# A change to a kernel

A Trainium2 kernel in Tile. Each change is traced through the code before it is run; then its result is given, and at the end why.

## The inputs

From the reference program:

~~~python
D_MODEL = 1024
BATCH = 1
SEQ = 256
DEPTH = 1
DEC_BATCH = 8
DEC_SEQ = 1
PAST_LEN = 1024
PAGE_SIZE = 128
MIX_WIDTH = D_MODEL
H_RET = 8
D_RET = MIX_WIDTH // (2 * H_RET)
H_ATT = 8
D_HEAD = MIX_WIDTH // (2 * H_ATT)
RET_W = H_RET * D_RET
ATT_W = H_ATT * D_HEAD
H_IDX = 8
D_IDX = 64
TOPK_MAX = 256
N_EXPERTS = 32
TOP_K = 4
D_FF = D_MODEL
SWIGLU_LIMIT = 7.0
SWIGLU_ALPHA = 1.702
ROPE_THETA = 10000.0
EPS = 1e-6
CHUNK = 128
Q_BLOCK = 128
IN_COLS = 4 * RET_W + 3 * ATT_W + H_IDX * D_IDX + D_IDX + H_IDX
kernel_name = 'hymba_retention_dsa_moe_adaln_step'
F32 = jnp.float32
_drawn_inputs = setup_inputs
def setup_inputs(seed: int = 0) -> dict:
    key = jax.random.key(seed)
    ks = jax.random.split(key, 32)
    n_pages = PAST_LEN // PAGE_SIZE
    n_used = DEC_BATCH * n_pages
    n_pool = n_used + n_used // 4
    def nrm(k, shape, scale):
        return jax.random.normal(k, shape, F32) * scale
    page_table = jax.random.permutation(ks[0], n_pool)[:n_used].reshape(DEC_BATCH, n_pages).astype(jnp.int32)
    return {
        'x_prompt': nrm(ks[1], (BATCH, SEQ, D_MODEL), 1.0),
        'x_sample': nrm(ks[2], (DEC_BATCH, DEC_SEQ, D_MODEL), 1.0),
        'cache_k': nrm(ks[3], (DEPTH, n_pool, PAGE_SIZE, H_ATT, D_HEAD), 1.0),
        'cache_v': nrm(ks[4], (DEPTH, n_pool, PAGE_SIZE, H_ATT, D_HEAD), 1.0),
        'cache_idx_k': nrm(ks[5], (DEPTH, n_pool, PAGE_SIZE, D_IDX), 1.0),
        'state_ret': nrm(ks[6], (DEPTH, DEC_BATCH, H_RET, D_RET, D_RET), 1.0),
        'page_table': page_table,
        'c_prompt': nrm(ks[7], (BATCH, D_MODEL), 1.0),
        'c_sample': nrm(ks[8], (DEC_BATCH, D_MODEL), 1.0),
        'ada_w': nrm(ks[9], (DEPTH, D_MODEL, 6 * D_MODEL), 0.5 * D_MODEL ** -0.5),
        'ada_b': nrm(ks[10], (DEPTH, 6 * D_MODEL), 0.02),
        'norm1_w': 1.0 + nrm(ks[11], (DEPTH, D_MODEL), 0.02),
        'w_in': nrm(ks[12], (DEPTH, D_MODEL, IN_COLS), D_MODEL ** -0.5),
        'q_norm_w': 1.0 + nrm(ks[13], (DEPTH, D_HEAD), 0.02),
        'k_norm_w': 1.0 + nrm(ks[14], (DEPTH, D_HEAD), 0.02),
        'idx_k_norm_w': 1.0 + nrm(ks[15], (DEPTH, D_IDX), 0.02),
        'ret_gn_w': 1.0 + nrm(ks[16], (DEPTH, RET_W), 0.02),
        'w_out': nrm(ks[17], (DEPTH, MIX_WIDTH, D_MODEL), MIX_WIDTH ** -0.5),
        'norm2_w': 1.0 + nrm(ks[18], (DEPTH, D_MODEL), 0.02),
        'router_w': nrm(ks[19], (DEPTH, D_MODEL, N_EXPERTS), D_MODEL ** -0.5),
        'router_b': nrm(ks[20], (DEPTH, N_EXPERTS), 0.01),
        'w_gate_up': nrm(ks[21], (DEPTH, N_EXPERTS, D_MODEL, 2 * D_FF), D_MODEL ** -0.5),
        'b_gate_up': nrm(ks[22], (DEPTH, N_EXPERTS, 2 * D_FF), 0.01),
        'w_down': nrm(ks[23], (DEPTH, N_EXPERTS, D_FF, D_MODEL), D_FF ** -0.5),
        'b_down': nrm(ks[24], (DEPTH, N_EXPERTS, D_MODEL), 0.01),
    }
def setup_inputs(seed=0):
    import zlib
    import numpy as np
    out = dict(_drawn_inputs(seed))
    spreads = {}
    factors = {'cache_k': 3.323,
     'cache_idx_k': 2.851,
     'q_norm_w': 8.0,
     'k_norm_w': 8.236,
     'idx_k_norm_w': 2.908,
     'ret_gn_w': 7.647,
     'router_b': 9.304,
     'b_gate_up': 28.694,
     'b_down': 35.625,
     'norm2_w': 3.842}
    for name, (base, spread) in spreads.items():
        noise = np.random.default_rng([zlib.crc32(name.encode()), seed]).standard_normal(out[name].shape)
        drawn = base * np.exp(spread * noise) if base else spread * noise
        out[name] = __import__('jax').numpy.asarray(drawn.astype(out[name].dtype))
    for name, factor in factors.items():
        out[name] = (out[name] * factor).astype(out[name].dtype)
    return out
~~~

## The kernel

This version passes the check below. Parts that the changes do not touch are left out, as marked.

~~~python
import math
from contextlib import ExitStack
import numpy as np
import concourse.bass as bass
import concourse.tile as tile
from concourse import mybir
from concourse._compat import with_exitstack
F32 = mybir.dt.float32
BF16 = mybir.dt.bfloat16
I32 = mybir.dt.int32
AF = mybir.ActivationFunctionType
ALU = mybir.AluOpType
AX = mybir.AxisListType
PSUM = bass.MemoryType.PSUM
D = 1024
NPAGE, PAGE = 8, 128
PAST = NPAGE * PAGE
KTOP_P, KTOP_S = 64, 256
NE, CAP = 32, 64
EPS = 1e-6
BIG = 1.0e30
PADV = -3.0e38
RING, RING2 = 5, 8
SPILL_AT = 15
def _consts():
# ... lines 26 to 29 left out
    def rot(pos):
        inv = np.power(f(10000.0), -np.arange(0, 64, 2, dtype=f) / f(64)).astype(f)
        a = pos.astype(f)[:, None] * inv[None, :]
        a = np.concatenate([a, a], -1)
        s = np.sin(a)
        s[:, :32] *= -1
        return np.cos(a).astype(f), s.astype(f)
    cp, sp = rot(np.arange(256))
    cs, ss = rot(np.full(128, PAST))
    c["cos"] = np.concatenate([cp[:128], cp[128:], cs], 1)
    c["sin"] = np.concatenate([sp[:128], sp[128:], ss], 1)
    lg = np.log1p(-np.power(f(2.0), -5.0 - np.arange(8, dtype=f))).astype(f)
    i = np.arange(128, dtype=f)
    rel = i[None, :] - i[:, None]
    dec = np.where(rel[:, None, :] >= 0, np.exp(np.maximum(rel, 0)[:, None, :] * lg[None, :, None]), 0).reshape(128, 1024)
    c["qdec"] = np.exp((i + 1)[:, None] * lg[None, :])
    c["kdec"] = np.exp((127 - i)[:, None] * lg[None, :])
# ... lines 47 to 58 left out
    c["kg8"] = (p % 8)[:, None]
    c["pidx"] = p[:, None]
    c["ones"] = np.ones((128, 128))
    c["hm"] = (t32[:, None] == np.arange(8)[None, :]) * 1.0
    c["bg"] = (np.arange(8)[None, None, :] == 4 * np.arange(2)[None, :, None] + g[:, None, None]).reshape(128, 16)
    c["pnm"] = ((np.arange(128) % 32)[None, None, :] == 4 * np.arange(2)[None, :, None] + g[:, None, None]).reshape(128, 256)
    c["bhm"] = ((t32 // 2)[:, None] == np.arange(8)[None, :]) & (t32[:, None] < 16)
    sr = np.zeros((128, 4, 2, 32))
    for pp in range(128):
        if t32[pp] < 16:
            sr[pp, g[pp], t32[pp] % 2, t32[pp] // 2] = 1
    c["srow"] = sr.reshape(128, 256)
    pers = {}
    pers["ident"] = np.eye(128)
# ... lines 73 to 75 left out
    pers["iota2"] = np.tile(io, 2)[None, :].repeat(128, 0)
    pers["iota256"] = np.arange(256)[None, :].repeat(128, 0)
    pers["rowp"] = (t32 == 0)[:, None].repeat(128, 1)
    pers["rows"] = ((t32 - 1)[:, None] == np.arange(32)[None, :]) & (t32[:, None] >= 1)
    pers["csel"] = np.zeros((128, 4, 32))
# ... lines 81 to 86 left out
    def pack(d):
        off, o, parts = {}, 0, []
        for k, v in d.items():
            v = np.asarray(v, f).reshape(128, -1)
            off[k] = (o, v.shape[1])
            o += v.shape[1]
            parts.append(v)
        return np.ascontiguousarray(np.concatenate(parts, 1)), off
    return pack(pers), pack(c), np.ascontiguousarray(dec, f)
@with_exitstack
def hybrid_step(ctx, tc, A, O, KP, KT, DEC, poff, toff, dbg=None, stop=None):
    nc = tc.nc
    dbg = dbg or {}
    V, S, G, T = nc.vector, nc.scalar, nc.gpsimd, nc.tensor
    def pool(name, bufs=1, space=None):
        kw = {} if space is None else {"space": space}
        return tc.tile_pool(name=name, bufs=bufs, **kw)
# ... lines 104 to 107 left out
    def wtile(src, shape):
        w = rings[wq[0] % len(rings)].tile([128, 2048], F32, name="w")
        n = int(np.prod(shape[1:]))
        v = w[:, :n]
        if len(shape) == 3:
            v = v.rearrange("p (a b) -> p a b", a=shape[1])
        nc.sync.dma_start(v, src)
        wq[0] += 1
        return v
    kp = per.tile([128, KP.shape[1]], F32, name="kp")
    S.dma_start(kp, KP)
    def P(n, rows=128):
        o, w = poff[n]
        return kp[:rows, o:o + w]
    ident = P("ident")
    x = per.tile([128, 3, D], F32, name="x")
    ada = per.tile([128, 3, 512], F32, name="ada")
    mixT = per.tile([128, 8, 288], F32, name="mixT")
    ones_b = per.tile([128, 128], BF16, name="ones_b")
    tri_b = per.tile([128, 128], BF16, name="tri_b")
    psx = ExitStack()
    ps = psx.enter_context(pool("ps", 1, PSUM))
    pre = ExitStack()
    prep = pre.enter_context(pool("pre"))
    b8 = pre.enter_context(pool("b8", 2))
    b4 = pre.enter_context(pool("b4", 4))
    b2 = pre.enter_context(pool("b2", 6))
    b1 = pre.enter_context(pool("b1", 8))
    kgp = pre.enter_context(pool("kgp", 6))
    def acc(name="acc"):
        return ps.tile([128, 512], F32, name="acc", bufs=4)
    def trp():
        return ps.tile([128, 512], F32, name="tr", bufs=3)
    def smp():
        return ps.tile([128, 512], F32, name="sm", bufs=1)
    kt_ = prep.tile([128, KT.shape[1]], F32, name="kt")
    S.dma_start(kt_, KT)
    def C(n, rows=128):
        o, w = toff[n]
        return kt_[:rows, o:o + w]
    def transpose(out, in_):
        k = in_.shape[0]
        T.transpose(out, in_, ident[:k, :k])
    cr = b4.tile([32, D], F32, name="t4")
# ... lines 152 to 154 left out
    adb = b8.tile([128, 2048], F32, name="t8")[:, :1536].rearrange("p (a b) -> p a b", a=3)
    G.memset(adb, 0.0)
    adn = b4.tile([128, D], F32, name="t4").rearrange("p (a b) -> p a b", a=2)
    G.memset(adn, 0.0)
    for j in range(4):
        ab = A["ada_b"]
        S.dma_start(adb[32 * j:32 * j + 9], bass.AP(tensor=ab.tensor, offset=ab.offset + 512 * j, ap=[[0, 9], [2048, 3], [1, 512]]))
    for q in range(2):
        for (w, n, j0) in (("norm1_w", 0, 2), ("norm2_w", 1, 0)):
            nw = A[w]
            S.dma_start(adn[32 * (j0 + q):32 * (j0 + q) + 9, n], bass.AP(tensor=nw.tensor, offset=nw.offset + 512 * q, ap=[[0, 9], [1, 512]]))
# ... lines 166 to 168 left out
    sg = b4.tile([32, D], F32, name="t4")
    S.activation(sg, cr, AF.Sigmoid)
    V.tensor_mul(sg, sg, cr)
    cT = prep.tile([128, 8, 32], F32, name="cT")
    pt = trp()
# ... lines 174 to 176 left out
    def ada_bank(b):
        pa = acc()
        for k in range(8):
            w = wtile(A["ada_w"][0, 128 * k:128 * k + 128, 2048 * b:2048 * b + 2048], [128, 2048])
            for j in range(4):
                T.matmul(pa[32 * j:32 * j + 32, :], cT[:, k, :], w[:, 512 * j:512 * j + 512],
                         start=(k == 0), stop=(k == 7))
        V.tensor_add(ada[:, b], pa, adb[:, b])
    def fold(b, n, j0):
        sl = slice(32 * j0, 32 * j0 + 64)
        V.scalar_tensor_tensor(ada[sl, b], ada[sl, b], 1.0, adn[sl, n], op0=ALU.add, op1=ALU.mult)
    ptab = A["page_table"]
    pt32 = prep.tile([128, 4], I32, name="pt32")
    for g in range(4):
        S.dma_start(pt32[:, g:g + 1], bass.AP(tensor=ptab.tensor, offset=ptab.offset + 16 * g, ap=[[1, 16], [0, 8], [1, 1]]))
    ptb = prep.tile([128, 64], I32, name="ptb")
    S.dma_start(ptb, bass.AP(tensor=ptab.tensor, offset=ptab.offset, ap=[[0, 128], [1, 64]]))
    ptf = prep.tile([128, 4], F32, name="ptf")
    V.tensor_copy(ptf, pt32)
    V.tensor_scalar(ptf, ptf, 8.0, C("kg8"), op0=ALU.mult, op1=ALU.add)
    gidx = prep.tile([128, 4], I32, name="gidx")
    V.tensor_copy(gidx, ptf)
    pay = prep.tile([128, 64, 2], BF16, name="pay")
    V.tensor_copy(pay[:, :, 0], ptb)
    V.tensor_copy(pay[:, :, 1], C("pidx").to_broadcast([128, 64]))
    iota_b = prep.tile([128, 256], BF16, name="iota_b")
    V.tensor_copy(iota_b, P("iota256"))
    V.memset(ones_b, 1.0)
    V.tensor_copy(tri_b, P("tri"))
    ikv = A["cache_idx_k"][0].rearrange("n (g k) d -> (n g) (k d)", g=8)
    def cached_index_keys(g2):
        o = b8.tile([128, 2048], F32, name="t8").rearrange("p (g q m) -> p g q m", g=2, q=8)
        for gg in range(2):
            t = b4.tile([128, D], F32, name="t4")
            g = 2 * g2 + gg
            G.indirect_dma_start(out=t, out_offset=None, in_=ikv,
                                 in_offset=bass.IndirectOffsetOnAxis(ap=gidx[:, g:g + 1], axis=0))
            for q0 in (0, 4):
                pt = trp()
# ... lines 216 to 218 left out
        return o
    ada_bank(0)
    fold(0, 0, 2)
    AB = prep.tile([128, 4, 128], F32, name="AB")
    pt = trp()
    for q in range(4):
        transpose(pt[:, 128 * q:128 * q + 128], ada[:, 0, 128 * q:128 * q + 128])
    V.tensor_copy(AB, pt.rearrange("p (a b) -> p a b", a=4))
    def rms(src, rows, n, scr):
        ss = prep.tile([128, 2], F32, name="rs", bufs=4)
        S.activation(scr, src, AF.Square, accum_out=ss[:rows, 0:1])
        S.activation(ss[:rows, 1:2], ss[:rows, 0:1], AF.Sqrt, bias=P("epsc", rows), scale=1.0 / n)
        r = prep.tile([128, 1], F32, name="rr", bufs=4)
        V.reciprocal(r[:rows], ss[:rows, 1:2])
        return r
    hT = prep.tile([128, 8, 288], F32, name="hT")
    xns = []
    for c in range(3):
        rows = 128 if c < 2 else 32
        xn = b4.tile([128, D], F32, name="t4")
# ... lines 239 to 241 left out
    for kk in range(4):
        pt = trp()
# ... lines 244 to 247 left out
        for u in range(2):
            k = 2 * kk + u
            j, q = divmod(k, 4)
            S.activation(hT[:, k, 0:256], pt[:, 256 * u:256 * u + 256], AF.Identity,
                         bias=AB[:, q, 32 * j:32 * j + 1], scale=AB[:, q, 64 + 32 * j:65 + 32 * j])
    G.memset(hT[:, :, 256:288], 0.0)
    pt = trp()
# ... lines 255 to 257 left out
    tm = prep.tile([128, 4, 2, 8], F32, name="tm")
# ... lines 259 to 265 left out
    if stop == "h":
        ada_bank(1)
        ada_bank(2)
        fold(2, 1, 0)
        nc.sync.dma_start(dbg["ada"], ada)
        pre.close()
        psx.close()
        return
    def t2():
        return b2.tile([128, 512], F32, name="t2")
    def t1():
        return b1.tile([128, 128], F32, name="t1")
    def t8():
        return b8.tile([128, 2048], F32, name="t8")
    def heads(ap, n):
        return ap.rearrange("p (h d) -> p h d", h=n)
    cosv = C("cos").rearrange("p (c d) -> p c d", c=3)
    sinv = C("sin").rearrange("p (c d) -> p c d", c=3)
    tab = {"one": (cosv, sinv)}
    nw = prep.tile([128, 3, 64], F32, name="nw")
    for n, w in enumerate(("q_norm_w", "k_norm_w", "idx_k_norm_w")):
        a = A[w]
        S.dma_start(nw[:, n], bass.AP(tensor=a.tensor, offset=a.offset, ap=[[0, 128], [1, 64]]))
        tc_, ts_ = prep.tile([128, 3, 64], F32, name="tc", bufs=4), prep.tile([128, 3, 64], F32, name="ts", bufs=4)
        bc = lambda ap, k: ap[:, None, :].to_broadcast([128, 3, k])
# ... lines 291 to 294 left out
    tc_, ts_ = prep.tile([128, 3, 64], F32, name="tc", bufs=4), prep.tile([128, 3, 64], F32, name="ts", bufs=4)
    G.tensor_scalar(tc_, cosv, 0.125, None, op0=ALU.mult)
    G.tensor_scalar(ts_, sinv, 0.125, None, op0=ALU.mult)
    tab["eighth"] = (tc_, ts_)
    def rope(out, z, which, c, n, scr):
        rows = z.shape[0]
        co, si = tab[which]
        t = scr()
        u = heads(t[:rows, :64 * n], n)
        def bc(a, lo, hi):
            return a[:rows, c, lo:hi][:, None, :].to_broadcast([rows, n, hi - lo])
        G.tensor_mul(u[:, :, 0:32], z[:, :, 32:64], bc(si, 0, 32))
        G.tensor_mul(u[:, :, 32:64], z[:, :, 0:32], bc(si, 32, 64))
        V.tensor_mul(out, z, bc(co, 0, 64))
        V.tensor_add(out, out, u)
    def head_norm(z, n, scr):
        rows = z.shape[0]
        t = scr()
        sq = heads(t[:rows, :64 * n], n)
        S.activation(sq, z, AF.Square)
        ss = prep.tile([128, 8], F32, name="hn", bufs=4)
        V.tensor_reduce(ss[:rows, :n], sq, axis=AX.X, op=ALU.add)
        S.activation(ss[:rows, :n], ss[:rows, :n], AF.Sqrt, bias=P("epsc", rows), scale=1.0 / 64)
        r = prep.tile([128, 8], F32, name="hr", bufs=4)
        V.reciprocal(r[:rows, :n], ss[:rows, :n])
        V.tensor_mul(z, z, r[:rows, :n, None].to_broadcast([rows, n, 64]))
# ... lines 321 to 334 left out
    win = A["w_in"][0].rearrange("(k p) n -> p k n", p=128)
    def zblock(col):
        w = [wtile(win[:, 4 * i:4 * i + 4, col:col + 512], [128, 4, 512]) for i in range(2)]
        return zmm(lambda k: w[k // 4][:, k % 4], 512)
    def qkt(name):
        return prep.tile([128, 4, 256], F32, name="qkT", bufs=3)
    def rowst():
        return prep.tile([128, 2, 512], F32, name="rows", bufs=3)
    def to_T(out, rows):
        pt = trp()
        for j in range(4):
            transpose(pt[:, 128 * j:128 * j + 128], rows[:, 128 * j:128 * j + 128])
        S.activation(out, pt.rearrange("p (j t) -> p j t", j=4), AF.Copy)
# ... lines 348 to 357 left out
    iq_s = prep.tile([128, 2, 64], F32, name="iq_s")
    rope(iq_s, heads(iq_s0, 2), "one", 2, 2, t1)
    pk, smk = zmm(lambda k: wi[k // 3][:, k % 3, 512:584], 72)
    ikT = prep.tile([128, 256], F32, name="ikT")
    iw = prep.tile([128, 2, 8], F32, name="iw")
    wsc = 8.0 ** -0.5 * 64.0 ** -0.5
    iks = prep.tile([32, 72], F32, name="iks")
    def ik_rows(z, rows, c):
        o = t1()[:rows, :].rearrange("p (e d) -> p e d", e=2)
        head_norm(z[:, None, :], 1, t1)
        rope(o[:, 0:1], z[:, None, :], "idx_k_norm_w", c, 1, t1)
        return o
# ... lines 370 to 376 left out
        pt = trp()
# ... lines 378 to 385 left out
    def sample_index():
        iqx = prep.tile([128, 8, 32], F32, name="iqx")
# ... lines 388 to 391 left out
        pt = trp()
# ... lines 393 to 402 left out
        pt = trp()
        transpose(pt[:, 0:32], wx)
        wsel = prep.tile([128, 8], F32, name="wsel")
# ... lines 406 to 408 left out
        for g2 in range(2):
# ... lines 410 to 415 left out
            rl = b4.tile([128, D], F32, name="t4")
# ... lines 417 to 422 left out
        pt = trp()
# ... lines 424 to 426 left out
        pr = t1()
        V.tensor_mul(heads(pr, 2), iq_s, rep[:, None, 0:64].to_broadcast([128, 2, 64]))
        s2 = prep.tile([128, 3, 2], F32, name="s2")
        V.tensor_reduce(s2[:, 0], heads(pr, 2), axis=AX.X, op=ALU.add)
        wj = t1()
        V.tensor_mul(wj[:, 0:8], rep[:, 64:72], C("hsel"))
        V.tensor_reduce(s2[:, 1], wj[:, 0:8].rearrange("p (j e) -> p e j", e=2), axis=AX.X, op=ALU.add)
        V.scalar_tensor_tensor(s2[:, 0], s2[:, 0], 0.0, s2[:, 1], op0=ALU.max, op1=ALU.mult)
        V.tensor_reduce(s2[:, 2, 0:1], s2[:, 0], axis=AX.X, op=ALU.add)
        V.tensor_scalar(wj[:, 8:16], C("selt"), s2[:, 2, 0:1], None, op0=ALU.mult)
        T.matmul(pcv[:, 8], C("e0"), wj[:, 8:16], start=True, stop=True)
        raw = prep.tile([128, 9, 8], F32, name="raw")
        V.tensor_copy(raw, pcv)
        sp = prep.tile([128, 9, 8], F32, name="spd")
        V.tensor_copy(sp[:, 0:8], raw[:, 0:8])
        V.tensor_scalar(sp[:, 8], raw[:, 8], C("padc"), None, op0=ALU.add)
        def count(s, thr):
            ge = prep.tile([128, 9, 8], BF16, name="ge", bufs=2)
            if thr is None:
                V.tensor_scalar(ge, s, 0.0, None, op0=ALU.is_ge)
            else:
                V.tensor_tensor(ge, s, thr[:, None, :].to_broadcast([128, 9, 8]), op=ALU.is_ge)
            pt = smp()
            T.matmul(pt[:, :72], ones_b, ge.rearrange("p c b -> p (c b)"), start=True, stop=True)
            n = prep.tile([128, 8], F32, name="cnt", bufs=2)
            V.tensor_reduce(n, pt[:, :72].rearrange("p (c b) -> p b c", c=9), axis=AX.X, op=ALU.add)
            return n
        n = count(sp, None)
        sig = prep.tile([128, 8], F32, name="sig")
        k2 = prep.tile([128, 8], F32, name="k2")
        V.tensor_scalar(sig, n, float(KTOP_S), None, op0=ALU.is_ge)
        V.tensor_scalar(k2, sig, float(2 * KTOP_S - PAST - 2), float(PAST + 2 - KTOP_S), op0=ALU.mult, op1=ALU.add)
        V.tensor_scalar(sig, sig, 2.0, -1.0, op0=ALU.mult, op1=ALU.add)
        sg_ = prep.tile([128, 9, 8], F32, name="sgn")
        V.tensor_mul(sg_, raw, sig[:, None, :].to_broadcast([128, 9, 8]))
        V.tensor_scalar(sg_[:, 8], sg_[:, 8], C("padc"), None, op0=ALU.add)
        cand = prep.tile([128, 8], I32, name="cand")
        V.memset(cand, 1 << 30)
        for bit in range(30, -1, -1):
            n = count(sg_, cand.bitcast(F32))
            rej = prep.tile([128, 8], I32, name="rej", bufs=2)
            V.tensor_tensor(rej, n, k2, op=ALU.is_lt)
            if bit:
                V.tensor_scalar(rej, rej, bit, 1 << (bit - 1), op0=ALU.logical_shift_left, op1=ALU.bitwise_xor)
            V.tensor_tensor(cand, cand, rej, op=ALU.bitwise_xor)
        thr = prep.tile([128, 8], F32, name="thr")
        V.tensor_mul(thr, cand.bitcast(F32), sig)
        ce = prep.tile([128, 9, 16], BF16, name="ce")
        tb = thr[:, None, :].to_broadcast([128, 9, 8])
        V.tensor_tensor(ce[:, :, 0:8], sp, tb, op=ALU.is_gt)
        V.tensor_tensor(ce[:, :, 8:16], sp, tb, op=ALU.is_equal)
        cef = ce.rearrange("p c b -> p (c b)")
        pt = trp()
        T.matmul(pt[:, :144], tri_b, cef, start=True, stop=False)
        for d in range(1, 9):
            T.matmul(pt[:, 16 * d:144], ones_b, cef[:, :144 - 16 * d], start=False, stop=(d == 8))
        for c in range(9):
            T.matmul(pt[:, 144:160], ones_b, cef[:, 16 * c:16 * c + 16], start=(c == 0), stop=(c == 8))
        px = prep.tile([128, 10, 16], F32, name="px")
        V.tensor_copy(px, pt[:, :160].rearrange("p (c b) -> p c b", c=10))
        need = prep.tile([128, 8], F32, name="need")
        V.tensor_scalar(need, px[:, 9, 0:8], -1.0, float(KTOP_S), op0=ALU.mult, op1=ALU.add)
        nb = need[:, None, :].to_broadcast([128, 9, 8])
        sel = prep.tile([128, 9, 8], BF16, name="sel")
        es = prep.tile([128, 9, 8], F32, name="es")
# ... lines 492 to 494 left out
        pos = prep.tile([128, 9, 8], F32, name="pos")
        V.tensor_tensor(pos, px[:, 0:9, 8:16], nb, op=ALU.min)
        V.tensor_add(pos, pos, px[:, 0:9, 0:8])
        V.scalar_tensor_tensor(pos, pos, 1.0, sel, op0=ALU.add, op1=ALU.mult)
        V.tensor_scalar(pos, pos, -1.0, None, op0=ALU.add)
        pt = trp()
        T.matmul(pt[:, 0:8], ones_b, sel[:, 8], start=True, stop=True)
        fl = prep.tile([128, 2, 8], F32, name="fl")
        fm = prep.tile([128, 2, 2], F32, name="fm")
# ... lines 504 to 508 left out
        for b in range(8):
            oh = b4.tile([128, 8, 256], BF16, name="t4")
# ... lines 511 to 516 left out
        rw = prep.tile([128, 16, 2], F32, name="rw")
        V.tensor_copy(rw, pr_[:, :32].rearrange("p (s e) -> p s e", e=2))
        rowi = prep.tile([128, 16], I32, name="rowi")
# ... lines 520 to 524 left out
    def qk_banks(nk, n, put):
        per_bank = 512 // nk
        for h0 in range(0, 4, per_bank):
            pb = [trp(), trp()]
            for i in range(per_bank):
                for e in range(2):
                    l, r = n(2 * (h0 + i) + e)
                    T.matmul(pb[e][:, nk * i:nk * i + nk], l, r, start=True, stop=True)
            for e in range(2):
                put(slice(2 * h0 + e, 2 * (h0 + per_bank), 2), pb[e].rearrange("p (i k) -> p i k", i=per_bank))
    for c in range(2):
        nk = 128 * (c + 1)
        rl = t8().rearrange("p (h k) -> p h k", h=8)
        def put(hs, pv):
            S.activation(rl[:, hs, :nk], pv, AF.Relu)
        qk_banks(nk, lambda h: (iqT[64 * (h % 2):64 * (h % 2) + 64, h // 2, 128 * c:128 * c + 128],
                                ikT[64 * (h % 2):64 * (h % 2) + 64, 0:nk]), put)
        sc = prep.tile([128, 256], F32, name="sc", bufs=2)[:, :nk]
# ... lines 543 to 545 left out
        for r in range(KTOP_P // 8):
            m8 = prep.tile([128, 8], F32, name="m8", bufs=2)
# ... lines 548 to 553 left out
    def normed(col, w, outp, outs):
# ... lines 555 to 567 left out
        o = prep.tile([128, 128], F32, name=w + "s")
# ... lines 569 to 572 left out
    def sample_rows(n, o):
        dst = O[n].rearrange("l b t h d -> (l b t) (h d)")
        for j in range(4):
            G.dma_start(dst[:, 128 * j:128 * j + 128], o[32 * j:32 * j + 8, :])
# ... lines 577 to 583 left out
    av_s = prep.tile([128, 128], F32, name="av_s")
    V.tensor_copy(av_s, sm[:, :128])
    sample_rows("v_sample", av_s)
    for c in range(2):
        nk = 128 * (c + 1)
        s = t8().rearrange("p (h k) -> p h k", h=8)
        def put(hs, pv):
            n = pv.shape[1]
            V.tensor_add(s[:, hs, :nk], pv, ams[c][:, None, :].to_broadcast([128, n, nk]))
        qk_banks(nk, lambda h: (aqT[64 * (h % 2):64 * (h % 2) + 64, h // 2, 128 * c:128 * c + 128],
                                akT[64 * (h % 2):64 * (h % 2) + 64, h // 2, 0:nk]), put)
        st = prep.tile([128, 3, 8], F32, name="st", bufs=2)
        V.tensor_reduce(st[:, 0], s[:, :, :nk], axis=AX.X, op=ALU.max)
        V.tensor_scalar(st[:, 0], st[:, 0], -0.125, None, op0=ALU.mult)
        for h in range(8):
            S.activation(s[:, h, :nk], s[:, h, :nk], AF.Exp, bias=st[:, 0, h:h + 1], scale=0.125, accum_out=st[:, 1, h:h + 1])
        V.reciprocal(st[:, 2], st[:, 1])
        for h in range(8):
            G.tensor_scalar(s[:, h, :nk], s[:, h, :nk], st[:, 2, h:h + 1], None, op0=ALU.mult)
        pT = [b4.tile([128, D], F32, name="t4").rearrange("p (h t) -> p h t", h=8) for _ in range(c + 1)]
# ... lines 604 to 616 left out
    def expand(rows):
        o = t2()
        V.tensor_mul(o.rearrange("p (j d) -> p j d", j=4), rows[:, None, :].to_broadcast([128, 4, 128]),
                     C("selg")[:, :, None].to_broadcast([128, 4, 128]))
        return o
    ck = A["cache_k"].rearrange("l n p h d -> (l n p) (h d)")
    cv = A["cache_v"].rearrange("l n p h d -> (l n p) (h d)")
    def gather(src, b, h):
        t = kgp.tile([128, 512], F32, name="kg")
        G.indirect_dma_start(out=t, out_offset=None, in_=src,
                             in_offset=bass.IndirectOffsetOnAxis(ap=rowi[:, 2 * b + h:2 * b + h + 1], axis=0))
        return t
    qkn = prep.tile([128, 2, 128], F32, name="qkn")
    pt = trp()
# ... lines 631 to 633 left out
    qx = prep.tile([128, 4, 8, 32], F32, name="qx")
# ... lines 635 to 639 left out
    for g2 in range(2):
        pS = acc()
        for h in range(2):
            kts = []
            for b in range(4):
# ... lines 645 to 648 left out
                kT = kgp.tile([128, 512], F32, name="kg")
# ... lines 650 to 660 left out
        s = prep.tile([128, 257], F32, name="ss_")
# ... lines 662 to 664 left out
        st = prep.tile([128, 3], F32, name="sst", bufs=2)
        V.tensor_reduce(st[:, 0:1], s, axis=AX.X, op=ALU.max)
        V.tensor_scalar(st[:, 0:1], st[:, 0:1], -0.125, None, op0=ALU.mult)
        S.activation(s, s, AF.Exp, bias=st[:, 0:1], scale=0.125, accum_out=st[:, 1:2])
# ... lines 669 to 672 left out
        pt = trp()
# ... lines 674 to 694 left out
    for c in range(2):
        z, o = t2(), t2()
        S.activation(z, rk_pc[c], AF.Copy)
        rope(heads(o, 8), heads(z, 8), "eighth", c, 8, t2)
        to_T(rkT[:, :, 128 * c:128 * c + 128], o)
        G.tensor_mul(heads(kd[:, c], 8), heads(o, 8), C("kdec")[:, :, None].to_broadcast([128, 8, 64]))
    z = t1()
    S.activation(z, rk_sm[:, :128], AF.Copy)
    rk_s = prep.tile([128, 128], F32, name="rk_s")
# ... lines 704 to 708 left out
    rv_s = prep.tile([128, 128], F32, name="rv_s")
    V.tensor_copy(rv_s, sm[:, :128])
    pc, sm = zblock(0)
    rqT = qkt("rqT")
    for c in range(2):
        z, o = t2(), t2()
        S.activation(z, pc[c], AF.Copy)
        rope(heads(o, 8), heads(z, 8), "one", c, 8, t2)
        to_T(rqT[:, :, 128 * c:128 * c + 128], o)
    z = t1()
    S.activation(z, sm[:, :128], AF.Copy)
    rq_s = prep.tile([128, 128], F32, name="rq_s")
# ... lines 721 to 723 left out
    for c in range(2):
        z = t2()
        S.activation(z, pc[c], AF.Sigmoid)
        V.tensor_mul(rg[:, c], pc[c], z)
    z = t1()
    S.activation(z, sm[:, :128], AF.Sigmoid)
    rg_s = prep.tile([128, 128], F32, name="rg_s")
    V.tensor_mul(rg_s, sm[:, :128], z)
    gnw = prep.tile([128, 512], F32, name="gnw")
    a = A["ret_gn_w"]
    S.dma_start(gnw, bass.AP(tensor=a.tensor, offset=a.offset, ap=[[0, 128], [1, 512]]))
    for c in range(2):
        G.tensor_mul(rg[:, c], rg[:, c], gnw)
    gnw_s = prep.tile([128, 128], F32, name="gnw_s")
    for j in range(4):
        S.dma_start(gnw_s[32 * j:32 * j + 32], bass.AP(tensor=a.tensor, offset=a.offset + 128 * j, ap=[[0, 32], [1, 128]]))
    def group_norm(o, gate, n, scr):
        rows = o.shape[0]
        m = prep.tile([128, 8], F32, name="gm", bufs=3)
        V.tensor_reduce(m[:rows, :n], o, axis=AX.X, op=ALU.add)
        V.tensor_scalar(m[:rows, :n], m[:rows, :n], 1.0 / 64, None, op0=ALU.mult)
        V.tensor_sub(o, o, m[:rows, :n, None].to_broadcast([rows, n, 64]))
        head_norm(o, n, scr)
        V.tensor_mul(o, o, gate)
    Sst = []
    for c in range(2):
# ... lines 750 to 754 left out
        s1 = prep.tile([128, 4, 64], F32, name="S1", bufs=2)
# ... lines 756 to 763 left out
    dec = b4.tile([128, D], F32, name="t4").rearrange("p (h i) -> p h i", h=8)
    S.dma_start(dec, DEC.rearrange("p (h i) -> p h i", h=8))
    for c in range(2):
        inn = b4.tile([128, D], F32, name="t4").rearrange("p (h i) -> p h i", h=8)
        def put(hs, pv):
            V.tensor_mul(inn[:, hs], pv, dec[:, hs])
# ... lines 770 to 790 left out
    def state_ap(a, j):
        return bass.AP(tensor=a.tensor, offset=a.offset + j * 8192, ap=[[64, 128], [32768, 8], [1, 64]])
# ... lines 793 to 795 left out
    pt = trp()
    transpose(pt[:, 0:128], rq_s)
    transpose(pt[:, 128:256], rk_s)
    rqk = prep.tile([128, 2, 128], F32, name="rqk")
    V.tensor_copy(rqk, pt[:, :256].rearrange("p (a b) -> p a b", a=2))
    qb = prep.tile([128, 4, 32], F32, name="qb")
# ... lines 802 to 809 left out
    ob = prep.tile([128, 64], F32, name="ob")
# ... lines 811 to 818 left out
    qs = prep.tile([128, 2], F32, name="qs")
    V.tensor_reduce(qs, heads(qk, 2), axis=AX.X, op=ALU.add)
# ... lines 821 to 827 left out
    pt = trp()
    transpose(pt[:, 0:128], o)
    V.tensor_copy(mixT[:, 0:4, 256:264], pt[:, :128].rearrange("p (j t) -> p j t", j=4)[:, :, 0:8])
    vx = b4.tile([128, D], F32, name="t4")
    V.tensor_mul(vx.rearrange("p (e t v) -> p e t v", e=2, t=8)[:, 0], rv_s[:, None, 0:64].to_broadcast([128, 8, 64]),
                 C("selt")[:, :, None].to_broadcast([128, 8, 64]))
    V.tensor_mul(vx.rearrange("p (e t v) -> p e t v", e=2, t=8)[:, 1], rv_s[:, None, 64:128].to_broadcast([128, 8, 64]),
                 C("selt")[:, :, None].to_broadcast([128, 8, 64]))
    for j in range(4):
        S.activation(st_[:, j], st_[:, j], AF.Copy, scale=C("g1s")[:, j:j + 1])
        pv = trp()
        for e in range(2):
            T.matmul(pv[64 * e:64 * e + 64, :], C("ones")[32 * j:32 * j + 32, 0:64], vx[32 * j:32 * j + 32, 512 * e:512 * e + 512],
                     start=True, stop=True, tile_position=(32 * j, 64 * e))
        for b in range(8):
            V.scalar_tensor_tensor(st_[:, j, b], pv[:, 64 * b:64 * b + 64], rqk[:, 1, 32 * j + b:32 * j + b + 1], st_[:, j, b],
                                   op0=ALU.mult, op1=ALU.add)
        G.dma_start(state_ap(O["ret_sample"], j), st_[:, j])
    ada_bank(1)
    ada_bank(2)
    fold(2, 1, 0)
    if stop == "mixp":
        nc.sync.dma_start(dbg["mixT"], mixT)
        pre.close()
        psx.close()
        return
    wo = A["w_out"][0].rearrange("(k p) n -> p k n", p=128)
    wot = [wtile(wo[:, 2 * k:2 * k + 2, :], [128, 2, D]) for k in range(4)]
    pre.close()
    lat = ctx.enter_context(pool("lat"))
    h2 = lat.tile([128, 2, D], F32, name="h2")
    accp = lat.tile([128, 2, D], F32, name="accp")
    accs = lat.tile([128, 512], F32, name="accs")
    biasT = lat.tile([128, 16, NE], F32, name="biasT")
    h2Ts = lat.tile([128, 8, 8], F32, name="h2Ts")
    comb = lat.tile([128, 3, NE], F32, name="comb")
    rankm = lat.tile([128, 2, NE], F32, name="rankm")
    cnt = lat.tile([128, NE], F32, name="cnt")
    cmax = lat.tile([128, 1], F32, name="cmax")
    cmi = lat.tile([128, 1], I32, name="cmi")
    gs = lat.tile([128, NE], F32, name="gs")
# ... lines 869 to 871 left out
    pre = ExitStack()
    prep = pre.enter_context(pool("pre3"))
    b4 = pre.enter_context(pool("b43", 5))
    def spread(b, j, out, sample):
        sl = slice(32 * j, 32 * j + 32)
        T.matmul(out, P("rows")[sl, :] if sample else P("rowp")[sl, :], ada[sl, b, :], start=True, stop=True,
                 tile_position=(32 * j, 0))
# ... lines 879 to 887 left out
    g1b = b4.tile([128, D], F32, name="t4")
    for n in range(2):
        pt = trp()
        spread(1, n, pt, False)
        S.activation(g1b[:, 512 * n:512 * n + 512], pt, AF.Copy)
    for c in range(2):
        t = b4.tile([128, D], F32, name="t4")
# ... lines 895 to 897 left out
    o4 = b4.tile([128, D], F32, name="t4")
    V.tensor_copy(o4[:, :256], sm[:, :256])
    t = b4.tile([128, D], F32, name="t4")[:32]
    gt = b4.tile([128, D], F32, name="t4")[:32]
    csel = P("csel").rearrange("p (j t) -> p j t", j=4)
    for n in range(2):
        pt = trp()
        spread(1, n, pt[:32, :], True)
        S.activation(gt[:, 512 * n:512 * n + 512], pt[:32, :], AF.Copy)
        pt = trp()
# ... lines 908 to 911 left out
    h2s = b4.tile([128, D], F32, name="t4")[:32]
# ... lines 913 to 923 left out
    h2T = prep.tile([128, 8, 288], F32, name="hT")
    for kk in range(4):
        pt = trp()
# ... lines 927 to 931 left out
    pt = trp()
# ... lines 933 to 941 left out
    rw_ = prep.tile([128, 8, NE], F32, name="rw_")
    S.dma_start(rw_, A["router_w"][0].rearrange("(k p) e -> p k e", p=128))
    rb = prep.tile([128, NE], F32, name="rb")
    a = A["router_b"]
    S.dma_start(rb, bass.AP(tensor=a.tensor, offset=a.offset, ap=[[0, 128], [1, NE]]))
    bd = b4.tile([128, D], F32, name="t4")[:NE]
    S.dma_start(bd, A["b_down"][0])
    bg = prep.tile([NE, 2048], F32, name="bg")
    S.dma_start(bg, A["b_gate_up"][0])
    for b in range(4):
        pt = trp()
# ... lines 953 to 955 left out
    selb = prep.tile([128, 3, NE], BF16, name="selb")
    G.memset(comb, 0.0)
    pl = smp()
    for c in range(3):
# ... lines 960 to 962 left out
        lg = prep.tile([128, 3, NE], F32, name="lg", bufs=3)
        V.tensor_add(lg[:rows, 0], pl[:rows, 32 * c:32 * c + 32], rb[:rows])
        m8 = prep.tile([128, 8], F32, name="m8", bufs=2)
        V.max(m8[:rows], lg[:rows, 0])
        mx = prep.tile([128, 3], F32, name="mx", bufs=3)
# ... lines 968 to 987 left out
    V.tensor_reduce(cmax, cnt, axis=AX.X, op=ALU.max)
    V.tensor_copy(cmi, cmax)
    cT2 = prep.tile([32, 3, 128], F32, name="cT2")
    pt = trp()
# ... lines 992 to 1000 left out
    pa = acc()
# ... lines 1002 to 1009 left out
    xgs = [lat.tile([128, 8, CAP], F32, name=f"xg{i}") for i in range(2)]
    for t in xgs:
        V.tensor_copy(t[:, :, 0:8], h2Ts)
    def expert(e, wg, wd, i, bias, rank, gate, gsc):
        oh = mp.tile([128, 2, 56], F32, name="oh")
        og = mp.tile([128, 2, 128], F32, name="og")
# ... lines 1016 to 1018 left out
        px = pm_.tile([128, 512], F32, name="px").rearrange("p (k t) -> p k t", k=8)
# ... lines 1020 to 1024 left out
        pg = [pm_.tile([128, 512], F32, name=f"pg{b}") for b in range(2)]
# ... lines 1026 to 1030 left out
        hs = mp.tile([128, 2, 512], F32, name="hs")
# ... lines 1032 to 1034 left out
        for b in range(2):
            pt = pm_.tile([128, 512], F32, name="pt", bufs=2)
            for q in range(4):
                transpose(pt[:, 128 * q:128 * q + 128], hs[:, b, 128 * q:128 * q + 128])
            t = mp.tile([128, 4, 2, 64], F32, name=f"hb{b}")
# ... lines 1040 to 1042 left out
        sg = mp.tile([128, 512], F32, name="sg")
        V.tensor_scalar(hb[0], hb[0], 7.0, None, op0=ALU.min)
        S.activation(sg, hb[0], AF.Sigmoid, scale=1.702)
        V.tensor_scalar(hb[1], hb[1], 7.0, -7.0, op0=ALU.min, op1=ALU.max)
        V.scalar_tensor_tensor(hb[1], hb[1], 1.0, hb[0], op0=ALU.add, op1=ALU.mult)
        V.tensor_mul(sg, sg, hb[1])
        at = sg.rearrange("p (q j t) -> p q j t", q=4, j=2)
        py = pm_.tile([128, 512], F32, name="py")
# ... lines 1051 to 1053 left out
        ys = mp.tile([128, 512], F32, name="ys")
        S.activation(ys, py, AF.Copy)
        pt = pm_.tile([128, 512], F32, name="pt", bufs=2)
        for c in range(2):
            transpose(pt[:, 128 * c:128 * c + 128], og[:, c])
        gT = mp.tile([128, 256], F32, name="gT")
# ... lines 1060 to 1062 left out
        for c in range(2):
            pz = [pm_.tile([128, 512], F32, name=f"pz{n}") for n in range(2)]
# ... lines 1065 to 1070 left out
    def spill():
        n = CAP - 8
        with tc.If(nc.values_load(cmi[0:1, 0:1], min_val=0, max_val=256) > n):
            rk = mp.tile([128, 2, NE], F32, name="rk", bufs=1)
            cf = mp.tile([128, NE], F32, name="cf", bufs=1)
            ci = mp.tile([128, NE], I32, name="ci", bufs=1)
            V.tensor_copy(rk, rankm)
            V.tensor_copy(cf, cnt)
            with tc.For_i(0, -(-256 // n) - 1, 1):
# ... lines 1080 to 1083 left out
                with tc.For_i(0, NE, 1) as ev:
                    left = nc.values_load(ci[0:1, bass.ds(ev, 1)], min_val=0, max_val=256)
                    with tc.If(left > 0):
                        col = mp.tile([128, 4], F32, name="col", bufs=1)
                        bcol = mp.tile([128, 16], F32, name="bcol", bufs=1)
# ... lines 1089 to 1104 left out
    for c in range(2):
        for n in range(2):
            sl = slice(512 * n, 512 * n + 512)
            pt = pm_.tile([128, 512], F32, name="pt", bufs=2)
            spread(2, 2 + n, pt, False)
            t = mp.tile([128, 512], F32, name="ys")
# ... lines 1111 to 1114 left out
    for n in range(2):
        sl = slice(512 * n, 512 * n + 512)
        pt = pm_.tile([128, 512], F32, name="pt", bufs=2)
        spread(2, 2 + n, pt[:32], True)
        t = mp.tile([128, 512], F32, name="ys")
        S.activation(t[:32], pt[:32], AF.Copy)
        py = pm_.tile([128, 512], F32, name="py")
# ... lines 1122 to 1125 left out
_OUTS = [((1, 256, 1024), "y_prompt"), ((8, 1, 1024), "y_sample"), ((1, 1, 256, 8, 64), "k_prompt"),
# ... lines 1127 to 1129 left out
def build(nc, inputs, debug=(), stop=None):
    arrays, A, O = {}, {}, {}
    for n, a in inputs.items():
        a = np.ascontiguousarray(a)
        arrays[f"in_{n}"] = a
        A[n] = nc.dram_tensor(f"in_{n}", a.shape, mybir.dt.from_np(a.dtype), kind="ExternalInput").ap()
    (kp, poff), (kt, toff), dec = _consts()
    arrays["const_p"], arrays["const_t"], arrays["const_d"] = kp, kt, dec
    DEC = nc.dram_tensor("const_d", dec.shape, F32, kind="ExternalInput").ap()
    KP = nc.dram_tensor("const_p", kp.shape, F32, kind="ExternalInput").ap()
    KT = nc.dram_tensor("const_t", kt.shape, F32, kind="ExternalInput").ap()
    for s, n in _OUTS:
        O[n] = nc.dram_tensor(f"out_{n}", s, F32, kind="ExternalOutput").ap()
    dbg = {n: nc.dram_tensor(f"dbg_{n}", s, F32, kind="ExternalOutput").ap() for n, s in debug}
    with tile.TileContext(nc) as tc:
        hybrid_step(tc, A, O, KP, KT, DEC, poff, toff, dbg=dbg, stop=stop)
    return arrays
def kernel(**inputs):
    import concourse.bacc as bacc
    from concourse.bass_utils import run_bass_kernel_spmd
    nc = bacc.Bacc("TRN2", target_bir_lowering=False, num_devices=1)
    arrays = build(nc, inputs)
    r = run_bass_kernel_spmd(nc, [arrays], core_ids=[0])
    return tuple(r.results[0][f"out_{n}"].reshape(s) for s, n in _OUTS)
~~~

## The check

Each version is built for the chip and then run in the instruction-level simulator with its race detector on. The run must end, and the outputs must be finite and agree with the reference within bounds. A version can fail by a data race, a semaphore race, a deadlock, NaN or inf, wrong values, a read of memory that it has not written, or a refusal by the build. The simulator fills memory that was never written with NaN and refuses most reads of bytes that still belong to an earlier tile. Tile gives a tile its slot at its first write; tiles of one tag take their slots in the order in which the code first writes them, while other ready work may be reordered; a deadlock over slots is found when the kernel is built.

## Change 1, to the kernel above

~~~diff
--- before.py
+++ after.py
@@ -56,6 +56,8 @@
     c["xm"] = (t32[:, None] % 4 == np.arange(4)[None, :]) * (t32[:, None] < 8) * 1.0
     c["e0"] = np.zeros((128, 128)); c["e0"][:, 0] = 1
     c["padc"] = np.where(p == 0, 0, PADV)[:, None]
+    o = np.array([[(1 << 30), 0x7F7FFFFF, 0x7F7FFFFF]] + [[1 << b, 2 << b, 3 << b] for b in range(28, -1, -2)], np.int32)
+    c["offs"] = o.reshape(1, -1).view(f).repeat(128, 0)
     c["kg8"] = (p % 8)[:, None]
     c["pidx"] = p[:, None]
     c["ones"] = np.ones((128, 128))
@@ -132,12 +134,12 @@
     b8 = pre.enter_context(pool("b8", 2))
     b4 = pre.enter_context(pool("b4", 4))
     b2 = pre.enter_context(pool("b2", 6))
-    b1 = pre.enter_context(pool("b1", 8))
+    b1 = pre.enter_context(pool("b1", 6))
     kgp = pre.enter_context(pool("kgp", 6))
     def acc(name="acc"):
         return ps.tile([128, 512], F32, name="acc", bufs=4)
     def trp():
-        return ps.tile([128, 512], F32, name="tr", bufs=3)
+        return ps.tile([128, 512], F32, name="tr", bufs=2)
     def smp():
         return ps.tile([128, 512], F32, name="sm", bufs=1)
     kt_ = prep.tile([128, KT.shape[1]], F32, name="kt")
@@ -152,17 +154,12 @@
     V.memset(cr, 0.0)
     S.dma_start(cr[0:1, :], A["c_prompt"])
     S.dma_start(cr[1:9, :], A["c_sample"])
-    adb = b8.tile([128, 2048], F32, name="t8")[:, :1536].rearrange("p (a b) -> p a b", a=3)
-    G.memset(adb, 0.0)
-    adn = b4.tile([128, D], F32, name="t4").rearrange("p (a b) -> p a b", a=2)
-    G.memset(adn, 0.0)
-    for j in range(4):
-        ab = A["ada_b"]
-        S.dma_start(adb[32 * j:32 * j + 9], bass.AP(tensor=ab.tensor, offset=ab.offset + 512 * j, ap=[[0, 9], [2048, 3], [1, 512]]))
-    for q in range(2):
-        for (w, n, j0) in (("norm1_w", 0, 2), ("norm2_w", 1, 0)):
-            nw = A[w]
-            S.dma_start(adn[32 * (j0 + q):32 * (j0 + q) + 9, n], bass.AP(tensor=nw.tensor, offset=nw.offset + 512 * q, ap=[[0, 9], [1, 512]]))
+    def ada_rows(w, cols):
+        t = b2.tile([128, 512], F32, name="t2")
+        G.memset(t, 0.0)
+        for j, col in cols:
+            S.dma_start(t[32 * j:32 * j + 9], bass.AP(tensor=w.tensor, offset=w.offset + col, ap=[[0, 9], [1, 512]]))
+        return t
     S.dma_start(x[:, 0:2, :], A["x_prompt"][0].rearrange("(c p) d -> p c d", p=128))
     V.memset(x[0:32, 2, :], 0.0)
     S.dma_start(x[0:8, 2, :], A["x_sample"].rearrange("b t d -> (b t) d"))
@@ -176,15 +173,17 @@
     V.tensor_copy(cT, pt[:, :256].rearrange("p (a b) -> p a b", a=8))
     def ada_bank(b):
         pa = acc()
+        bias = ada_rows(A["ada_b"], [(j, 2048 * b + 512 * j) for j in range(4)])
         for k in range(8):
             w = wtile(A["ada_w"][0, 128 * k:128 * k + 128, 2048 * b:2048 * b + 2048], [128, 2048])
             for j in range(4):
                 T.matmul(pa[32 * j:32 * j + 32, :], cT[:, k, :], w[:, 512 * j:512 * j + 512],
                          start=(k == 0), stop=(k == 7))
-        V.tensor_add(ada[:, b], pa, adb[:, b])
-    def fold(b, n, j0):
+        V.tensor_add(ada[:, b], pa, bias)
+    def fold(b, w, j0):
         sl = slice(32 * j0, 32 * j0 + 64)
-        V.scalar_tensor_tensor(ada[sl, b], ada[sl, b], 1.0, adn[sl, n], op0=ALU.add, op1=ALU.mult)
+        nw = ada_rows(A[w], [(j0, 0), (j0 + 1, 512)])
+        V.scalar_tensor_tensor(ada[sl, b], ada[sl, b], 1.0, nw[sl], op0=ALU.add, op1=ALU.mult)
     ptab = A["page_table"]
     pt32 = prep.tile([128, 4], I32, name="pt32")
     for g in range(4):
@@ -218,7 +217,7 @@
                 S.activation(o[:, gg, q0:q0 + 4], pt.rearrange("p (q m) -> p q m", q=4), AF.Copy)
         return o
     ada_bank(0)
-    fold(0, 0, 2)
+    fold(0, "norm1_w", 2)
     AB = prep.tile([128, 4, 128], F32, name="AB")
     pt = trp()
     for q in range(4):
@@ -266,7 +265,7 @@
     if stop == "h":
         ada_bank(1)
         ada_bank(2)
-        fold(2, 1, 0)
+        fold(2, "norm2_w", 0)
         nc.sync.dma_start(dbg["ada"], ada)
         pre.close()
         psx.close()
@@ -440,37 +439,41 @@
         sp = prep.tile([128, 9, 8], F32, name="spd")
         V.tensor_copy(sp[:, 0:8], raw[:, 0:8])
         V.tensor_scalar(sp[:, 8], raw[:, 8], C("padc"), None, op0=ALU.add)
-        def count(s, thr):
-            ge = prep.tile([128, 9, 8], BF16, name="ge", bufs=2)
+        def count(s, thr, n):
+            ge = prep.tile([128, 3, 9, 8], BF16, name="ge", bufs=2)
             if thr is None:
-                V.tensor_scalar(ge, s, 0.0, None, op0=ALU.is_ge)
+                V.tensor_scalar(ge[:, 0], s, 0.0, None, op0=ALU.is_ge)
             else:
-                V.tensor_tensor(ge, s, thr[:, None, :].to_broadcast([128, 9, 8]), op=ALU.is_ge)
-            pt = smp()
-            T.matmul(pt[:, :72], ones_b, ge.rearrange("p c b -> p (c b)"), start=True, stop=True)
-            n = prep.tile([128, 8], F32, name="cnt", bufs=2)
-            V.tensor_reduce(n, pt[:, :72].rearrange("p (c b) -> p b c", c=9), axis=AX.X, op=ALU.add)
-            return n
-        n = count(sp, None)
+                V.tensor_tensor(ge, s[:, None].to_broadcast([128, 3, 9, 8]), thr[:, :, None, :].to_broadcast([128, 3, 9, 8]), op=ALU.is_ge)
+            pt = ps.tile([128, 512], F32, name="th", bufs=1)
+            T.matmul(pt[:, :72 * n], ones_b, ge.rearrange("p i c b -> p (i c b)")[:, :72 * n], start=True, stop=True)
+            c = prep.tile([128, 3, 8], F32, name="cnt", bufs=2)
+            V.tensor_reduce(c[:, :n], pt[:, :72 * n].rearrange("p (i c b) -> p i b c", i=n, c=9), axis=AX.X, op=ALU.add)
+            return c
+        n = count(sp, None, 1)
         sig = prep.tile([128, 8], F32, name="sig")
         k2 = prep.tile([128, 8], F32, name="k2")
-        V.tensor_scalar(sig, n, float(KTOP_S), None, op0=ALU.is_ge)
+        V.tensor_scalar(sig, n[:, 0], float(KTOP_S), None, op0=ALU.is_ge)
         V.tensor_scalar(k2, sig, float(2 * KTOP_S - PAST - 2), float(PAST + 2 - KTOP_S), op0=ALU.mult, op1=ALU.add)
         V.tensor_scalar(sig, sig, 2.0, -1.0, op0=ALU.mult, op1=ALU.add)
         sg_ = prep.tile([128, 9, 8], F32, name="sgn")
         V.tensor_mul(sg_, raw, sig[:, None, :].to_broadcast([128, 9, 8]))
         V.tensor_scalar(sg_[:, 8], sg_[:, 8], C("padc"), None, op0=ALU.add)
-        cand = prep.tile([128, 8], I32, name="cand")
-        V.memset(cand, 1 << 30)
-        for bit in range(30, -1, -1):
-            n = count(sg_, cand.bitcast(F32))
-            rej = prep.tile([128, 8], I32, name="rej", bufs=2)
-            V.tensor_tensor(rej, n, k2, op=ALU.is_lt)
-            if bit:
-                V.tensor_scalar(rej, rej, bit, 1 << (bit - 1), op0=ALU.logical_shift_left, op1=ALU.bitwise_xor)
-            V.tensor_tensor(cand, cand, rej, op=ALU.bitwise_xor)
+        offs = C("offs").rearrange("p (t i) -> p t i", i=3).bitcast(I32)
+        pref = prep.tile([128, 8], I32, name="pref")
+        V.memset(pref, 0)
+        for t in range(16):
+            bit = 30 - 2 * t
+            cand = prep.tile([128, 3, 8], I32, name="cand", bufs=2)
+            V.tensor_tensor(cand, offs[:, t, :, None].to_broadcast([128, 3, 8]), pref[:, None, :].to_broadcast([128, 3, 8]), op=ALU.bitwise_or)
+            n = count(sg_, cand.bitcast(F32), 3)
+            V.tensor_tensor(n, n, k2[:, None, :].to_broadcast([128, 3, 8]), op=ALU.is_ge)
+            up = prep.tile([128, 8], I32, name="up", bufs=2)
+            with nc.allow_low_precision("counts up to 3"):
+                V.tensor_reduce(up, n.rearrange("p i b -> p b i"), axis=AX.X, op=ALU.add)
+            V.scalar_tensor_tensor(pref, up, bit, pref, op0=ALU.logical_shift_left, op1=ALU.bitwise_or)
         thr = prep.tile([128, 8], F32, name="thr")
-        V.tensor_mul(thr, cand.bitcast(F32), sig)
+        V.tensor_mul(thr, pref.bitcast(F32), sig)
         ce = prep.tile([128, 9, 16], BF16, name="ce")
         tb = thr[:, None, :].to_broadcast([128, 9, 8])
         V.tensor_tensor(ce[:, :, 0:8], sp, tb, op=ALU.is_gt)
@@ -584,6 +587,7 @@
     av_s = prep.tile([128, 128], F32, name="av_s")
     V.tensor_copy(av_s, sm[:, :128])
     sample_rows("v_sample", av_s)
+    ada_bank(1)
     for c in range(2):
         nk = 128 * (c + 1)
         s = t8().rearrange("p (h k) -> p h k", h=8)
@@ -708,6 +712,8 @@
         S.activation(rv[:, c], pc[c], AF.Copy)
     rv_s = prep.tile([128, 128], F32, name="rv_s")
     V.tensor_copy(rv_s, sm[:, :128])
+    ada_bank(2)
+    fold(2, "norm2_w", 0)
     pc, sm = zblock(0)
     rqT = qkt("rqT")
     for c in range(2):
@@ -843,9 +849,6 @@
             V.scalar_tensor_tensor(st_[:, j, b], pv[:, 64 * b:64 * b + 64], rqk[:, 1, 32 * j + b:32 * j + b + 1], st_[:, j, b],
                                    op0=ALU.mult, op1=ALU.add)
         G.dma_start(state_ap(O["ret_sample"], j), st_[:, j])
-    ada_bank(1)
-    ada_bank(2)
-    fold(2, 1, 0)
     if stop == "mixp":
         nc.sync.dma_start(dbg["mixT"], mixT)
         pre.close()
~~~

### Trace

1. The diff, in order.
 - `_consts`: a new table `offs`, 16 rows of 3 int32 patterns viewed as float32, in KT.
 - Pools: `b1` goes 8 to 6; PSUM tag `tr` goes 3 to 2.
 - The long-lived `adb` (slot of `t8`) and `adn` (slot of `t4`) go; `ada_rows` makes a `t2` tile per call.
 - `ada_bank` and `fold` use it; `fold` now takes a weight name; three callers follow.
 - `count`: three thresholds at once, tiles `ge` [128,3,9,8] and `cnt` [128,3,8], new PSUM tag `th`.
 - The search loop: 16 radix-4 trips with `cand`, `up`, `pref`; `thr` reads `pref`.
 - `ada_bank(1)` moves after `sample_rows("v_sample", av_s)`; `ada_bank(2)` and `fold` move after `rv_s`; the old calls go.

2. Table size. `range(28, -1, -2)` gives 28, 26, ..., 0, which is 15 rows; with the first row there are 16, so 48 columns. `rearrange("p (t i) -> p t i", i=3)` gives t=16. The largest value, 0x7F7FFFFF, fits int32. `view(f)` keeps bits and `np.asarray(v, f)` does not convert float32. Every pattern is a finite float, subnormals included, so the input carries no NaN. The local `o` is only proved harmless for the printed lines.

3. PSUM. Before: acc 4 + tr 3 + sm 1 = 8 banks. After: acc 4 + tr 2 + sm 1 + th 1 = 8. The Trainium skill's PSUM page gives 8 banks of 2 KiB; this is exactly full. The `count` matmul writes 72*3 = 216 fp32 columns, 864 bytes, in one bank. `th` has a bank of its own and its single matmul has start and stop true, so no other group is cleared.

4. Does any printed code hold three `tr` tiles? `qk_banks` makes `pb = [trp(), trp()]`, two, filled by matmuls and then read by `put`; `put` allocates no `tr`. The second trip (`per_bank` 2, h0=2) waits for those reads, which depend on nothing later. `to_T`, the AB transpose, the state update (`pv` per j) and `spread` hold one each. `pcv`, `rep` and `pr_` are allocated in left-out lines of `sample_index`; their tags are not visible. For the printed holders two slots suffice.

5. Does `b1` at 6 starve? In `ik_rows`, `o`, then a scratch in `head_norm`, then a scratch in `rope`: three at most. In `sample_index`, `pr` and `wj`, plus whatever the left-out lines hold. The `z, o = t2(), t2()` pairs and their scratch take none of these. No printed place reaches six.

6. Space. `offs` +192 B; `ge` 144 to 432 B, two buffers, +576; `cnt` 32 to 96, two, +128; `cand` 32 to 192 in total, +160; `pref` +32; `up` replaces `rej`, 0. Sum +1088 B. `b1` gives back 2*512 = 1024 B. Net growth is 64 B per partition; the total cannot be formed from the printed lines, and the growth is small.

7. `ada_rows` contents. For `ada_bank(b)`, column `2048 * b + 512 * j` lands in rows 32j to 32j+8. The old pattern `[2048, 3]` put the same element in `adb[:, b]`. For norm1, `[(2, 0), (3, 512)]` equals the old j0+q with 512*q; for norm2, (0,0), (1,512). `G.memset(t, 0.0)` writes all 128 rows before the row DMAs, which overlap it and are ordered as tracked writes by Tile. So `V.tensor_add(ada[:, b], pa, bias)` reads no unwritten byte. `nw[sl]` starts at partition 64 or 0, as does `ada[sl, b]`: the same quadrant for both SBUF inputs, so the Vector page's hang with different quadrants does not arise.

8. Slots in `ada_bank`. `bias` is first written before the loop, and `pa` in the loop; the add releases both. `t2` has six slots; each pending rope use holds z, o and a scratch. `fold` asks for one after `bias` is read. No cycle appears.

9. Moved banks. Bank 1 writes `ada[:, 1]`, bank 2 `ada[:, 2]`. The printed early reader, the AB transpose, reads `ada[:, 0]`. Readers of banks 1 and 2 are `spread(1, ...)` and `spread(2, ...)`, after both. `fold` follows `ada_bank(2)` in code and overlaps its bytes. At bank 2, `pc` of the value block has been copied to `rv` and `sm` to `rv_s`, so `zblock(0)` finds its accumulators; one `pa` fits in four. Each ada bank uses eight weight tiles in the ring, each consumed by matmuls on that trip; nothing waits for a later weight. `cT` is in `prep`, open until `pre.close()`.

10. Search, shapes. `offs[:, t, :, None]` is [128,3,1] broadcast to [128,3,8]; `pref[:, None, :]` matches. The comparison operands [128,3,9,8] have three free dimensions: steps 0/8/1 for `s`, 8/0/1 for `thr`. That is within the three-dimensional pattern the DVE page names for the two-tensor form. The reduce reads "p i b c", [128,3,8,9], and writes [128,3,8]. With n=1 only `ge[:, 0]` is written and only columns 0 to 71 are read, so no stale part enters.

11. Search, values. Trip 0: bit 30, candidates 0x40000000 and FLT_MAX twice. `k2` is 256 (sign 1: -514+770) or 770, and no score reaches FLT_MAX, so `up` is 0 or 1 and `pref` is 0 or 1<<30; the sign bit cannot be set. Trip 1: bit 28, offsets 0x10000000, 0x20000000, 0x30000000; over 0x40000000 the largest is 0x70000000, finite. Trip 7: bit 16, 1<<16, 2<<16, 3<<16. Trip 15: bit 0, offsets 1, 2, 3. Counts fall as positive candidates rise, so the sum of accepted tests is the digit. Is a NaN candidate possible? It needs a prefix near 0x7F800000, which requires 256 scores of that size; excluded. The end value is the greatest 31-bit pattern with count at least `k2`, as the old loop gives.

12. Arithmetic. OR and shift work on raw bits, per the DVE scalar-operand page: raw lanes and saturating shifts. `up` is int32 in 0..3, and at trip 0 no score reaches FLT_MAX, so `up << 30` only occurs for 0 or 1. The reduce to int32 sits inside `allow_low_precision`. `pref` is input and output of an elementwise op at identical addresses. The integer immediate `bit` was passed to a `tensor_scalar` before; whether `scalar_tensor_tensor` encodes it the same way the Trainium skill does not say, beyond immediates being raw in bit mode.

13. Same-engine dependences `cand` to `ge`, `n` to `up` to `pref` are tile accesses, so Tile emits the waits. `cand.bitcast(F32)` names the same tile. `th` with one buffer makes the next matmul wait for the reduce, which never waits on it.

14. Weighing. No fault follows from the printed lines. The riskiest new access is the integer shift-and-OR into `pref`, closed by `up` staying within one base-4 digit (0 or 1 at bit 30). Next is `tr` at two buffers, closed for the printed holders by `qk_banks` needing exactly two. The remaining doubt is in left-out holders and the immediate. The forecast is a pass.

Verdict before the run: it passes the check (chance of passing: 77 in 100).

### Result

The version passed the check.

## Why change 1 passed

A near version produced NaN or inf:

~~~text
NonfiniteError: const_t has 256 nonfinite elements, 0.11983223487118035%
~~~

From that version to this one:

~~~diff
--- before.py
+++ after.py
@@ -57,5 +57,5 @@
     c["e0"] = np.zeros((128, 128)); c["e0"][:, 0] = 1
     c["padc"] = np.where(p == 0, 0, PADV)[:, None]
-    o = np.array([[(1 << 30), 0x7F800000, 0x7F800000]] + [[1 << b, 2 << b, 3 << b] for b in range(28, -1, -2)], np.int32)
+    o = np.array([[(1 << 30), 0x7F7FFFFF, 0x7F7FFFFF]] + [[1 << b, 2 << b, 3 << b] for b in range(28, -1, -2)], np.int32)
     c["offs"] = o.reshape(1, -1).view(f).repeat(128, 0)
     c["kg8"] = (p % 8)[:, None]
~~~

The easiest place to break was the first row of the new `offs` table. Trip 0 tests one real candidate, `1 << 30`. The other two must always be rejected, because an `up` of 2 or 3 shifted by 30 would reach the sign bit.

Infinity, 0x7F800000, looks natural for an unreachable threshold. But the row is viewed as float32 and packed into KT, the input `const_t`. The near version had it twice in the row, and `.repeat(128, 0)` copies the row to 128 partitions: 2 * 128 = 256. That is the message's "const_t has 256 nonfinite elements", and the first row is the only difference between the versions. The rule comes from the message: a nonfinite element in this input is refused, whatever the search would have done with it.

The passing line uses 0x7F7FFFFF, the largest finite float32. No score reaches it, so both tests count zero and `up` is 0 or 1. Later rows top out at 0x30000000 and are finite; ORed onto `pref` they only approach infinity's pattern if the counts accept scores that large.

The PSUM exchange also holds: 4 `acc`, 2 `tr`, 1 `sm` and 1 `th` make 8 banks, and `qk_banks` holds two `tr` tiles at once.

The trace in hindsight. The forecast was right. Step 2 decided it, finding every pattern in `offs` finite; step 11 supplied why FLT_MAX is always rejected. The recounted sums agree: 48 table columns, 216 PSUM columns, 8 banks, 1088 bytes added against 1024 given back, and `k2` of 256 or 770. Step 2 asked about the input's finiteness, the very point on which the near version failed. The pass settles, for the build and simulator, step 12's doubt about the immediate in `scalar_tensor_tensor` and the unseen `tr` and `t1` holders of steps 4 and 5, which rested on left-out lines. Step 9 counted accumulators only for the second moved bank; at `ada_bank(1)` the neighbouring holders are partly left out, and the pass shows that they fit. Behaviour on a chip: not run.

To carry over. When integer bit patterns are stored in a float32 constant input, check every entry as a float: a sentinel meant to be unreachable must be finite, and the comparison must still reject it.
